# Moving the transposes of the merged branch output in the mixer from the tensor engine and PSUM to DMA transposes over 16-bit planes, with new semaphores and a reordered mixer tail

A Trainium2 kernel in raw Bass, reviewed for correctness before it was run.

## The reference

~~~python
import jax, jax.numpy as jnp
from jax import lax
import numpy as np
D_MODEL = 1024
BATCH = 1
SEQ = 256
DEPTH = 2
RET_HEADS = 4
RET_HEAD_DIM = D_MODEL // 8
D_RET = RET_HEADS * RET_HEAD_DIM
RET_CHUNK = 128
ROPE_BASE = 10000.0
POOL_WINDOWS = (2, 4, 8, 16)
POOL_GROUPS = 4
POOL_GROUP_DIM = D_MODEL // 8
D_POOL = POOL_GROUPS * POOL_GROUP_DIM
POOL_OUT_GROUP_DIM = D_MODEL // POOL_GROUPS
D_CONV = D_MODEL // 2
CONV_WIDTH = 31
D_FF = 2816
N_BRANCHES = 3
EPS = 1e-6
D_IN = 4 * D_RET + D_POOL + 2 * D_CONV + N_BRANCHES * D_MODEL
kernel_name = "hybrid_retention_pool_conformer_macaron"
def rmsnorm(x, g):
    xf = x.astype(jnp.float32)
    y = xf * lax.rsqrt(jnp.mean(xf * xf, axis=-1, keepdims=True) + EPS)
    return (y * g.astype(jnp.float32)).astype(x.dtype)
def layernorm(x, g, b):
    xf = x.astype(jnp.float32)
    mu = jnp.mean(xf, axis=-1, keepdims=True)
    var = jnp.mean(jnp.square(xf - mu), axis=-1, keepdims=True)
    y = (xf - mu) * lax.rsqrt(var + EPS)
    return (y * g.astype(jnp.float32) + b.astype(jnp.float32)).astype(x.dtype)
def swiglu_ffn(x, w_in, w_out):
    gate, up = jnp.split(x @ w_in, 2, axis=-1)
    return (jax.nn.silu(gate) * up) @ w_out
def rotary(x, cos, sin):
    half = x.shape[-1] // 2
    x1, x2 = x[..., :half], x[..., half:]
    return jnp.concatenate([x1 * cos - x2 * sin, x2 * cos + x1 * sin], axis=-1)
def retention(q, k, v, positions):
    in_dtype = q.dtype
    B, S, _ = q.shape
    H, dh, C = RET_HEADS, RET_HEAD_DIM, RET_CHUNK
    N = S // C
    q = q.astype(jnp.float32).reshape(B, S, H, dh)
    k = k.astype(jnp.float32).reshape(B, S, H, dh)
    v = v.astype(jnp.float32).reshape(B, S, H, dh)
    inv_freq = ROPE_BASE ** (-jnp.arange(dh // 2, dtype=jnp.float32) / (dh // 2))
    ang = positions.astype(jnp.float32)[..., None] * inv_freq
    cos = jnp.cos(ang)[:, :, None, :]
    sin = jnp.sin(ang)[:, :, None, :]
    q = rotary(q, cos, sin)
    k = rotary(k, cos, sin) * (dh ** -0.5)
    qc = q.reshape(B, N, C, H, dh)
    kc = k.reshape(B, N, C, H, dh)
    vc = v.reshape(B, N, C, H, dh)
    log_gamma = jnp.log1p(-(2.0 ** (-5.0 - jnp.arange(H, dtype=jnp.float32))))
    idx = jnp.arange(C, dtype=jnp.float32)
    diff = idx[:, None] - idx[None, :]
    decay_in = jnp.where(diff >= 0, jnp.exp(log_gamma[:, None, None] * jnp.maximum(diff, 0.0)), 0.0)
    scores = jnp.einsum('bnihd,bnjhd->bnhij', qc, kc) * decay_in
    inner = jnp.einsum('bnhij,bnjhe->bnihe', scores, vc)
    kv_decay = jnp.exp(log_gamma[:, None] * (C - 1 - idx))
    chunk_kv = jnp.einsum('bnjhd,hj,bnjhe->nbhde', kc, kv_decay, vc)
    chunk_decay = jnp.exp(log_gamma * C)[None, :, None, None]
    def step(state, kv):
        return state * chunk_decay + kv, state
    _, prev_states = lax.scan(step, jnp.zeros_like(chunk_kv[0]), chunk_kv)
    q_decay = jnp.exp(log_gamma[:, None] * (idx + 1.0))
    cross = jnp.einsum('bnihd,hi,nbhde->bnihe', qc, q_decay, prev_states)
    out = (inner + cross).reshape(B, S, H, dh)
    out = out * lax.rsqrt(jnp.mean(out * out, axis=-1, keepdims=True) + EPS)
    return out.reshape(B, S, D_RET).astype(in_dtype)
def pool_mixer(p, w_pool, pool_scale):
    B, S, _ = p.shape
    G = POOL_GROUP_DIM
    pf = p.astype(jnp.float32)
    csum = jnp.pad(jnp.cumsum(pf, axis=1), ((0, 0), (1, 0), (0, 0)))
    t = jnp.arange(S, dtype=jnp.float32)
    outs = []
    for gi, w in enumerate(POOL_WINDOWS):
        c = csum[:, :, gi * G:(gi + 1) * G]
        upper = c[:, 1:]
        lower = jnp.concatenate([jnp.zeros((B, w - 1, G), jnp.float32), c[:, :S - w + 1]], axis=1)
        count = jnp.minimum(t + 1.0, float(w))[None, :, None]
        pooled = (upper - lower) / count - pf[:, :, gi * G:(gi + 1) * G]
        outs.append(jnp.einsum('bsg,go->bso', pooled.astype(p.dtype), w_pool[gi]))
    return jnp.concatenate(outs, axis=-1) * pool_scale
def conv_module(c_in, conv_w, conv_b, ln_g, ln_b, w_conv_out):
    a, b = jnp.split(c_in, 2, axis=-1)
    u = a * jax.nn.sigmoid(b)
    u_pad = jnp.pad(u, ((0, 0), (CONV_WIDTH - 1, 0), (0, 0)))
    y = lax.conv_general_dilated(u_pad, conv_w[:, None, :], window_strides=(1,), padding='VALID',
                                 dimension_numbers=('NWC', 'WIO', 'NWC'),
                                 feature_group_count=D_CONV) + conv_b
    y = jax.nn.silu(layernorm(y, ln_g, ln_b))
    return y @ w_conv_out
def setup_inputs(seed: int = 0) -> dict:
    key = jax.random.key(seed)
    ks = jax.random.split(key, 24)
    f32 = jnp.float32
    L, D = DEPTH, D_MODEL
    def nrm(k, shape, scale):
        return jax.random.normal(k, shape, f32) * scale
    def gain(k, shape):
        return 1.0 + 0.05 * jax.random.normal(k, shape, f32)
    return {
        "x": jax.random.normal(ks[0], (BATCH, SEQ, D), f32),
        "positions": jnp.broadcast_to(jnp.arange(SEQ, dtype=jnp.int32)[None, :], (BATCH, SEQ)),
        "norm_ffn1": gain(ks[1], (L, D)),
        "w_ffn1_in": nrm(ks[2], (L, D, 2 * D_FF), D ** -0.5),
        "w_ffn1_out": nrm(ks[3], (L, D_FF, D), D_FF ** -0.5),
        "norm_mix": gain(ks[4], (L, D)),
        "w_in": nrm(ks[5], (L, D, D_IN), D ** -0.5),
        "gate_bias": nrm(ks[6], (L, N_BRANCHES * D), 0.02),
        "w_ret_out": nrm(ks[7], (L, D_RET, D), D_RET ** -0.5),
        "w_pool": nrm(ks[8], (L, POOL_GROUPS, POOL_GROUP_DIM, POOL_OUT_GROUP_DIM), POOL_GROUP_DIM ** -0.5),
        "pool_scale": gain(ks[9], (L, D)),
        "conv_w": nrm(ks[10], (L, CONV_WIDTH, D_CONV), CONV_WIDTH ** -0.5),
        "conv_b": nrm(ks[11], (L, D_CONV), 0.02),
        "conv_ln_g": gain(ks[12], (L, D_CONV)),
        "conv_ln_b": nrm(ks[13], (L, D_CONV), 0.02),
        "w_conv_out": nrm(ks[14], (L, D_CONV, D), D_CONV ** -0.5),
        "w_out": nrm(ks[15], (L, D, D), D ** -0.5),
        "norm_ffn2": gain(ks[16], (L, D)),
        "w_ffn2_in": nrm(ks[17], (L, D, 2 * D_FF), D ** -0.5),
        "w_ffn2_out": nrm(ks[18], (L, D_FF, D), D_FF ** -0.5),
        "norm_final": gain(ks[19], (D,)),
    }
def reference(x, positions, norm_ffn1, w_ffn1_in, w_ffn1_out, norm_mix, w_in, gate_bias,
              w_ret_out, w_pool, pool_scale, conv_w, conv_b, conv_ln_g, conv_ln_b, w_conv_out,
              w_out, norm_ffn2, w_ffn2_in, w_ffn2_out, norm_final):
    B, S, D = x.shape
    split_points = np.cumsum([D_RET, D_RET, D_RET, D_RET, D_POOL, 2 * D_CONV]).tolist()
    for l in range(DEPTH):
        x = x + 0.5 * swiglu_ffn(rmsnorm(x, norm_ffn1[l]), w_ffn1_in[l], w_ffn1_out[l])
        u = rmsnorm(x, norm_mix[l])
        proj = u @ w_in[l]
        q, k, v, g, p, c, gates = jnp.split(proj, split_points, axis=-1)
        y_ret = (retention(q, k, v, positions) * jax.nn.silu(g)) @ w_ret_out[l]
        y_pool = pool_mixer(p, w_pool[l], pool_scale[l])
        y_conv = conv_module(c, conv_w[l], conv_b[l], conv_ln_g[l], conv_ln_b[l], w_conv_out[l])
        gates = jax.nn.sigmoid(gates + gate_bias[l]).reshape(B, S, N_BRANCHES, D)
        merged = gates[:, :, 0] * y_ret + gates[:, :, 1] * y_pool + gates[:, :, 2] * y_conv
        x = x + merged @ w_out[l]
        x = x + 0.5 * swiglu_ffn(rmsnorm(x, norm_ffn2[l]), w_ffn2_in[l], w_ffn2_out[l])
    return rmsnorm(x, norm_final)
_drawn_inputs = setup_inputs
def setup_inputs(seed=0):
    import zlib
    import numpy as np
    out = dict(_drawn_inputs(seed))
    spreads = {}
    factors = {'gate_bias': 8.0, 'conv_b': 3.251, 'conv_ln_b': 7.02}
    for name, (base, spread) in spreads.items():
        noise = np.random.default_rng([zlib.crc32(name.encode()), seed]).standard_normal(out[name].shape)
        drawn = base * np.exp(spread * noise) if base else spread * noise
        out[name] = __import__('jax').numpy.asarray(drawn.astype(out[name].dtype))
    for name, factor in factors.items():
        out[name] = (out[name] * factor).astype(out[name].dtype)
    return out
~~~

## The kernel before

This version passed the check below.

Parts that the change does not touch are left out, as marked.

~~~python
from contextlib import ExitStack
import concourse.bass as bass
import numpy as np
from concourse import mybir
ALU = mybir.AluOpType
ACT = mybir.ActivationFunctionType
F32 = mybir.dt.float32
F32R = mybir.dt.float32r
BF16 = mybir.dt.bfloat16
I32 = mybir.dt.int32
U8 = mybir.dt.uint8
U16 = mybir.dt.uint16
P = 128
L = 2
D = 1024
S = 256
T = S // P
KT = D // P
F = 2816
FT = F // P
FB = F // 256
HEADS, DH = 4, 128
GROUPS = 4
CH = 4
TAPS = 31
PAD = TAPS - 1
NB = 512
EPS = 1e-6
ROPE_BASE = 10000.0
WINDOWS = (2, 4, 8, 16)
OUT_CHUNKS = [list(range(4)), [4, 5]] + [list(range(k, k + 4)) for k in range(6, FT, 4)]
FFN_CHUNKS = FB + len(OUT_CHUNKS)
MIX = FFN_CHUNKS
# ... lines 34 to 36 left out
CHUNKS = FFN2 + FFN_CHUNKS
HALVES = 2 * CHUNKS
ALL_HALVES = L * HALVES
HALF_AT = 2048
HALF = P * HALF_AT
W_IN_BLOCK = {M_A: 5, M_B: 6, M_Q: 0, M_K: 1, M_V: 2, M_G: 3, M_P: 4, M_GATE_POOL: 9,
              M_GATE_POOL + 1: 10, M_GATE_RET: 7, M_GATE_RET + 1: 8, M_GATE_CONV: 11,
              M_GATE_CONV + 1: 12}
POOLED, RET, CONV = 0, 1, 2
GATE_OF = {POOLED: 1, RET: 0, CONV: 2}
M_GATE = [M_GATE_POOL, M_GATE_RET, M_GATE_CONV]
M_BRANCH = [M_POOL, M_RET, M_CONV]
RAWS = 7
HIGHS = 5
FIRST = 4
QUARTERS = 4 * FIRST
HALF_SIZE = dict.fromkeys(range(CHUNKS), 2048)
HALF_SIZE[FB + 1] = HALF_SIZE[FFN2 + FB + 1] = 1024
HALF_SIZE[M_POOL] = 512
IN_BANK = {g: g % 2 for g in range(FB)}
# ... lines 57 to 61 left out
PAR_GAIN = {0: 0, 1: KT, 3: 2 * KT}
PAR_CONV_W = 3 * KT
PAR_CONV_B = PAR_CONV_W + CH * TAPS
PAR_LN_G = PAR_CONV_B + CH
PAR_LN_B = PAR_LN_G + CH
PARAMS = PAR_LN_B + CH
TWO_PI_PARTS = []
# ... lines 69 to 74 left out
ANGLES_READY = 1 + T + 2 + len(TWO_PI_PARTS) + 1
ROUND = 1.5 * 2.0 ** 23
PI_BELOW = 3.1415925
NORM_AT = {0: 0, 1: 1, 3: 2}
SEAM = {key: i for i, key in enumerate([(0, 1), (0, 3), (1, 0), (1, 1), (1, 3)])}
ADDS_BEFORE = {0: CHUNKS - 1, 1: MIX - 1, 3: FFN2 - 1}
def trunk(nc, x_in, positions, weights_in, gate_bias, pool_scale, norm_final, params, ident_in,
          inv_freq_in, decay_in, band_in, x_first_in, out):
    with ExitStack() as ctx:
        def sb(name, shape, dt=F32):
            return ctx.enter_context(nc.sbuf_tensor(name, shape, dt))
        def sem(name):
            return ctx.enter_context(nc.semaphore(name))
# ... lines 88 to 160 left out
        def planes(name, at):
            return nc.alloc_sbuf_tensor_at(name, [P, T, 2, HEADS, P], U16, offset=at)
        qk_planes = planes("qk_planes", qk_planes_at)
        qkT_planes = planes("qkT_planes", qk_planes_at + 4096)
        ret_planes = planes("ret_planes", ret_planes_at)
        retT_planes = planes("retT_planes", ret_planes_at + 4096)
        end[0] = max(end[0], ffn_end)
        bias = place("bias", [P, D])
        arena = sb("arena", [P, end[0] - arena_from], U8)
        merged = qk
        rot = st
        retT_whole = pin
        weighted = gates
        ysilu = v
        acc = ctx.enter_context(nc.psum_tensor("acc", [P, T, 2, NB], F32))
        tr = ctx.enter_context(nc.psum_tensor("tr", [P, 2, NB], F32))
        ret = ctx.enter_context(nc.psum_tensor("ret", [P, T, NB], F32))
        x_landed = [sem(f"x_landed{t}") for t in range(T)]
        x_first_landed = [sem(f"x_first_landed{k}") for k in range(KT)]
        ident_landed = sem("ident_landed")
        par_landed = sem("par_landed")
        pos_landed = sem("pos_landed")
        tables_landed = sem("tables_landed")
        raw_landed = [sem(f"raw_landed{i}") for i in range(RAWS)]
        first_landed = [sem(f"first_landed{i}") for i in range(QUARTERS)]
        bias_landed = sem("bias_landed")
# ... lines 187 to 229 left out
        ret_lo_ready = sem("ret_lo_ready")
        inner_done = sem("inner_done")
        head_sumsq_ready = sem("head_sumsq_ready")
        head_meansq_ready = sem("head_meansq_ready")
        head_eps_added = sem("head_eps_added")
        head_rs_ready = sem("head_rs_ready")
        ret_ready = sem("ret_ready")
        side_hi_ready = sem("side_hi_ready")
        conv_lo_ready = sem("conv_lo_ready")
        gate_ready = sem("gate_ready")
        merged_ret = sem("merged_ret")
        merged_all = sem("merged_all")
        ln_stats_ready = sem("ln_stats_ready")
        ln_mean_ready = sem("ln_mean_ready")
        ln_var_ready = sem("ln_var_ready")
        ln_rstd_ready = sem("ln_rstd_ready")
        ln_shift_ready = sem("ln_shift_ready")
        constants_set = sem("constants_set")
        setup_dve = sem("setup_dve")
        setup_act = sem("setup_act")
        warm_set = sem("warm_set")
        end_meansq_ready = sem("end_meansq_ready")
        end_eps_added = sem("end_eps_added")
        end_totalled = sem("end_totalled")
        end_rs_ready = sem("end_rs_ready")
# ... lines 255 to 258 left out
        PRODUCT = {}
        USE_OF_BANK = {}
        TURN = {}
# ... lines 262 to 268 left out
        def columns(n):
            return slice(n * NB, (n + 1) * NB)
        def bank(name):
            return tr[:, TURN[name] % 2, :]
        def first_x(k):
# ... lines 274 to 276 left out
        def loads(hf):
            return hf // RAWS + (hf % RAWS >= FIRST)
        def size(hf):
            return HALF_SIZE[hf // 2 % CHUNKS]
        def wait_half_used(e, hf):
# ... lines 282 to 284 left out
            elif second:
                e.wait_ge(mm_done, PRODUCT[l, g, 1, 1 if (l, g, 1, 1) in PRODUCT else 0])
            else:
                e.wait_ge(front_used, l * (CHUNKS - 1) + g + (g < M_POOL))
# ... lines 289 to 293 left out
        def wait_tr_full(e, name):
            e.wait_ge(tr_full, TURN[name] + 1)
        def wait_tr_taken(e, name):
            e.wait_ge(tr_taken[TURN[name] % 2], TURN[name] // 2 + 1)
        def load_first_x(e, k):
            if k == 0:
# ... lines 300 to 308 left out
        def _(pe):
# ... lines 310 to 312 left out
            def wait_acc_free(l, g, t, n, b):
                before = uses[t][b]
                USE_OF_BANK[l, g, t, n] = b, before
                uses[t][b] += 1
                pe.wait_ge(taken[t][b], before)
            def wait_tr_free(name):
                k = len(TURN)
                TURN[name] = k
                pe.wait_ge(tr_taken[k % 2], k // 2)
            def product(o, lhs, rhs, first, last):
                (a_hi, a_lo), (b_hi, b_lo) = lhs, rhs
# ... lines 324 to 326 left out
            def weights(hf, a, n):
                s = slice(a, a + n)
                return w_hi[:, hf % HIGHS, s], w_lo[:, hf % RAWS, s]
            def xT(k, t):
                return xT_hi[:, k, tokens(t)], xT_lo[:, k, tokens(t)]
            def in_block(l, g, t, norm=None, mid={}):
                b = IN_BANK[g]
                wait_acc_free(l, g, t, 0, b)
                for k in range(KT):
                    hf = l * HALVES + 2 * g + k // 4
                    if t == 0 and k % 4 == 0:
                        pe.wait_ge(lo_split, splits(hf))
                    if norm is not None and k % 4 == 0:
                        pe.wait_ge(x_lo_ready, piece(l, norm, t, k // 4) + 1)
                    mm = product(acc[:, t, b, :], xT(k, t), weights(hf, k % 4 * NB, NB),
                                 k == 0, k == KT - 1)
# ... lines 343 to 348 left out
            def first_blocks():
                for g in (0, 1):
# ... lines 351 to 353 left out
                    for k in range(KT):
                        w_high, w_low = weights(2 * g + k // 4, k % 4 * NB, NB)
                        if g == k == 0:
                            pe.wait_ge(first_x_hi, 1)
                        pe.wait_ge(first_hi, KT * g + k + 1)
                        for t in range(T):
                            nc.tensor.matmul(acc[:, t, b, :], xT_hi[:, k, tokens(t)], w_high,
                                             start=k == 0, stop=False)
                        if g == 0:
                            pe.wait_ge(first_x_lo, k + 1)
                        for t in range(T):
                            nc.tensor.matmul(acc[:, t, b, :], xT_lo[:, k, tokens(t)], w_high,
                                             start=False, stop=False)
                        pe.wait_ge(first_lo, KT * g + k + 1)
                        for t in range(T):
                            mm = nc.tensor.matmul(acc[:, t, b, :], xT_hi[:, k, tokens(t)], w_low,
# ... lines 370 to 374 left out
            def two_blocks(l, g, norm):
# ... lines 376 to 378 left out
                in_block(l, g + 1, 1)
            def wide(l, g, use, t, lhs, ks, first, last, mid={}):
                m = len(ks) // 2
                for n in (0, 1):
# ... lines 383 to 386 left out
                    for i, k in enumerate(ks):
                        hf = l * HALVES + 2 * g + i // m
                        if t == 0 and n == 0 and i % m == 0:
                            pe.wait_ge(lo_split, splits(hf))
                        mm = product(acc[:, t, b, :], lhs(k, t),
                                     weights(hf, i % m * D + n * NB, NB),
                                     first and i == 0, closed and i == len(ks) - 1)
                        if t == 1 and n == 1 and i == m - 1:
                            mm.then_inc(front_used, 1)
                        if i == len(ks) - 1 and (last or t == n == 1):
                            done(mm, (l, g, t, n if last else 0))
                        if (n, i) in mid:
                            mid[n, i]()
            def transpose4(name, sources):
                wait_tr_free(name)
                for i, s in enumerate(sources):
                    mm = nc.tensor.transpose(bank(name)[:, i * P:(i + 1) * P], s, ident)
                mm.then_inc(tr_full, 1)
            def turn_merged(l, t, c):
                pe.wait_ge(merged_all, l * 4 + 2 * t + c + 1)
                transpose4(("m", l, t, c), [merged[:, t, c, i * P:(i + 1) * P] for i in range(4)])
            def turn_y(l, t):
                if l == t == 0:
                    pe.wait_ge(ident_landed, 16)
                pe.wait_ge(conv_step, (l + 1) * CH * TAPS)
                transpose4(("y", l, t), [y[:, c, tokens(t)] for c in range(CH)])
            def turn_yn(l, i):
                for t in range(T):
                    wait_tr_taken(pe, ("y", l, t))
                transpose4(("yn", l, i), [pin[:, t, (2 * i + c) * P:(2 * i + c + 1) * P]
                                          for c in (0, 1) for t in range(T)])
            def hT(k, t):
                return hT_hi[:, k, tokens(t)], hT_lo[:, k, tokens(t)]
            def ffn(l, f, after):
                g0, norm = f * FFN2, 3 * f
                if l + f == 0:
                    first_blocks()
# ... lines 424 to 429 left out
                def step(i, t):
                    ks = OUT_CHUNKS[i]
                    if t == 0:
                        pe.wait_ge(hT_lo_ready, (2 * l + f) * FB + ks[-1] // 2 + 1)
                    if i == final and t == 1 and not after:
                        last_products(l, g0 + FB + i, ks)
# ... lines 436 to 448 left out
            def last_products(l, g, ks):
# ... lines 450 to 455 left out
                for part in (0, 1):
# ... lines 457 to 461 left out
                    done(mm, (l, g, 1, 1 + part))
            def side(k, t):
                return sideT_hi[:, k, tokens(t)], sideT_lo[:, k, tokens(t)]
            def pooled(l, i):
                name = ("pooled", l, i)
                if l == 0:
                    pe.wait_ge(tables_landed, 32)
                for t in range(T):
                    wait_acc_taken(pe, l, M_P, t)
                wait_tr_free(name)
                for c in (0, 1):
# ... lines 473 to 479 left out
            def scores(l, hd):
                name = ("scores", l, hd)
                pe.wait_ge(qk_whole, (l + 1) * 2 * T)
                wait_tr_free(name)
                nc.tensor.matmul(bank(name)[:, 0:S], qkT[:, 1, hd, 0:P], qkT[:, 0, hd, :],
                                 start=True, stop=True)
                nc.tensor.matmul(bank(name)[:, S:S + P], qkT[:, 1, hd, P:S], qkT[:, 0, hd, P:S],
                                 start=True, stop=True).then_inc(tr_full, 1)
            def inner(l, hd):
                wait_tr_taken(pe, ("scores", l, hd))
                for t in range(T):
                    wait_acc_taken(pe, l, M_V, t)
                s = slice(hd * P, (hd + 1) * P)
                nc.tensor.matmul(ret[:, 0, s], st[:, hd % 2, 0:P], v[:, 0, s],
# ... lines 494 to 496 left out
                nc.tensor.matmul(ret[:, 1, s], st[:, hd % 2, S:S + P], v[:, 1, s],
                                 start=False, stop=True).then_inc(inner_done, 1)
            def pool_product(l):
                for t in range(T):
                    for n in (0, 1):
# ... lines 502 to 504 left out
                        if t == 0:
                            pe.wait_ge(lo_split, splits(hf))
                        wait_tr_taken(pe, ("pooled", l, n))
                        for grp in (2 * n, 2 * n + 1):
                            c = (grp - 2 * n) * 256
# ... lines 510 to 512 left out
            def mixer(l):
# ... lines 514 to 535 left out
                in_block(l, M_GATE_RET + 1, 1)
                for t in range(T):
                    pe.wait_ge(ret_lo_ready, l * T + t + 1)
                    wide(l, M_RET, M_RET, t, side, range(4), True, True)
                in_block(l, M_GATE_CONV, 0)
                in_block(l, M_GATE_CONV, 1, mid={5: lambda: turn_y(l, 0), 7: lambda: turn_y(l, 1)})
                in_block(l, M_GATE_CONV + 1, 0)
                in_block(l, M_GATE_CONV + 1, 1, mid={2: lambda: turn_yn(l, 0),
                                                     3: lambda: turn_yn(l, 1)})
                pe.wait_ge(conv_lo_ready, l * 2 + 1)
                wide(l, M_CONV, M_CONV, 0, side, range(4), True, True,
                     {(0, 1): lambda: pe.wait_ge(conv_lo_ready, l * 2 + 2)})
                wide(l, M_CONV, M_CONV, 1, side, range(4), True, True,
                     {(0, 1): lambda: turn_merged(l, 0, 0), (1, 1): lambda: turn_merged(l, 0, 1)})
                wait_tr_taken(pe, ("m", l, 0, 0))
                wide(l, M_OUT, M_OUT, 0, xT, range(4), True, False,
                     {(0, 2): lambda: turn_merged(l, 1, 0), (1, 1): lambda: turn_merged(l, 1, 1)})
                wait_tr_taken(pe, ("m", l, 0, 1))
                wide(l, M_OUT + 1, M_OUT, 0, xT, range(4, 8), False, True)
                wait_tr_taken(pe, ("m", l, 1, 0))
                wide(l, M_OUT, M_OUT, 1, xT, range(4), True, False)
                wait_tr_taken(pe, ("m", l, 1, 1))
                wide(l, M_OUT + 1, M_OUT, 1, xT, range(4, 8), False, True)
            def keep_busy(n):
                warm = scale_row[:].bitcast(BF16)
                for _ in range(n):
                    nc.tensor.matmul(ret[:, 0, :], warm[:, 0:P], warm[:, 0:NB], start=True, stop=True)
            pe.wait_ge(warm_set, 1)
            keep_busy(10)
            for l in range(L):
                ffn(l, 0, (l, 1))
                mixer(l)
                ffn(l, 1, (l + 1, 0) if l + 1 < L else None)
        @block.sync
        def _(sp):
            def turn_h(l, f, b):
                at = (2 * l + f) * FB + b
                sp.wait_ge(h_split, T * (at + 1))
                sp.wait_ge(h_whole, at)
                sp.dma_start_transpose(hT_planes[:].rearrange("p a (g n) -> p (a g) n", n=P),
                                       h_planes[:].rearrange("p a k t n -> p (a k t n)")
                                       ).then_inc(h_turned, 16)
            def turn_x(l, norm, t, c):
                at = piece(l, norm, t, c)
                sp.wait_ge(x_split, at + 1)
                sp.wait_ge(x_joined, at)
                sp.dma_start_transpose(xT_planes[:].rearrange("p a (g n) -> p (a g) n", n=P),
                                       x_planes.rearrange("p a k n -> p (a k n)")
                                       ).then_inc(x_turned, 16)
            def turn_u(l, t):
                sp.wait_ge(u_split, l * T + t + 1)
                sp.dma_start_transpose(qkT_planes[:, t].rearrange("p a h n -> p (a h) n"),
                                       qk_planes[:, t].rearrange("p a h n -> p (a h n)")
                                       ).then_inc(u_turned[t], 16)
            def turn_qk(l, i, t):
                at = 2 * T * l + T * i + t
                sp.wait_ge(qk_split, at + 1)
                if at >= T:
                    sp.wait_ge(qk_whole, at - T + 1)
                sp.dma_start_transpose(qkT_planes[:, t].rearrange("p a h n -> p (a h) n"),
                                       qk_planes[:, t].rearrange("p a h n -> p (a h n)")
                                       ).then_inc(qk_turned[t], 16)
            def turn_ret(l, t):
                sp.wait_ge(ret_split, l * T + t + 1)
                sp.dma_start_transpose(retT_planes[:, t].rearrange("p a h n -> p (a h) n"),
                                       ret_planes[:, t].rearrange("p a h n -> p (a h n)")
                                       ).then_inc(ret_turned[t], 16)
            def half_in(hf):
                return weights_in[hf * HALF:(hf + 1) * HALF].rearrange("(p n) -> p n", p=P)
            for i in range(QUARTERS):
                if 3 <= i < KT:
                    load_first_x(sp, i)
                s = columns(i % 4)
                sp.dma_start(raw[:, i // 4, s], half_in(i // 4)[:, s]
                             ).then_inc(first_landed[i], 16)
            for t in range(T):
                sp.dma_start(x[:, t, :], x_in.rearrange("a (t p) d -> p (a t) d", p=P)[:, t, :]
                             ).then_inc(x_landed[t], 16)
            for hf in range(FIRST, ALL_HALVES):
                if hf >= RAWS:
                    wait_half_used(sp, hf - RAWS)
                n = size(hf)
                sp.dma_start(raw[:, hf % RAWS, 0:n], half_in(hf)[:, 0:n]
                             ).then_inc(raw_landed[hf % RAWS], 16)
                for at, norm in ((0, 0), (MIX, 1), (FFN2, 3)):
                    if (hf // HALVES, norm) in SEAM:
                        for ahead, t, c in ((2, 0, 0), (2, 0, 1), (3, 1, 0), (4, 1, 1)):
                            if hf % HALVES == 2 * at + ahead:
                                turn_x(hf // HALVES, norm, t, c)
                l, g = hf // HALVES, (hf % HALVES - RAWS - 1) // 2
                for f in (0, 1):
                    if hf % 2 == 0 and f * FFN2 <= g < f * FFN2 + FB:
                        turn_h(l, f, g - f * FFN2)
                for t in range(T):
                    if hf % HALVES == 2 * M_B + t + RAWS:
                        turn_u(l, t)
                    if hf % HALVES == 2 * M_K + RAWS:
                        turn_qk(l, 0, t)
                    if hf % HALVES == 2 * M_V + RAWS:
                        turn_qk(l, 1, t)
                    if hf % HALVES == 2 * M_POOL + 1 + RAWS:
                        turn_ret(l, t)
            for t in range(T):
                sp.wait_ge(out_ready[1], t + 1)
                sp.dma_start(out.rearrange("a (t p) d -> p (a t) d", p=P)[:, t, columns(1)],
                             weighted[:, t, columns(1)]).then_inc(stored, 16)
            sp.wait_ge(stored, 16 * 2 * T)
        @block.scalar
        def _(act):
# ... lines 645 to 647 left out
            def cast(hf):
                if hf >= ALL_HALVES:
                    return
                n = size(hf)
                act.wait_ge(raw_landed[hf % RAWS], 16 * loads(hf))
                if hf // 2 % CHUNKS == M_POOL:
                    act.wait_ge(pool_scaled, 2 * (hf // HALVES) + hf % 2 + 1)
# ... lines 655 to 658 left out
            def cast_first(i):
                hf, s = i // 4, columns(i % 4)
                act.wait_ge(first_landed[i], 16)
                nc.scalar.copy(w_hi[:, hf, s], raw[:, hf, s]).then_inc(first_hi, 1)
            def first_x_high(k):
                act.wait_ge(x_first_landed[k], 16)
                nc.scalar.activation(xT_hi[:, k, :], first_x(k), ACT.Copy, scale=x_first[:, k:k + 1]
                                     ).then_inc(x_hi_ready, 1)
            def wait_x(l, norm, t, c):
                if l == 0 and norm == 0:
                    act.wait_ge(x_landed[t], 16)
                elif norm == 0:
                    wait_acc_taken(act, l - 1, FFN2 + FB, t, c)
                else:
                    wait_acc_taken(act, l, FB if norm == 1 else M_OUT, t, c)
            def split_x(l, norm, t, c):
                wait_x(l, norm, t, c)
# ... lines 676 to 694 left out
            def split_h(l, f, b, t):
                at = (2 * l + f) * FB + b
                wait_acc_taken(act, l, f * FFN2 + b, t)
                act.wait_ge(h_turned, 16 * at)
                nc.scalar.copy(h_planes[:, :, :, t, :],
                               h[:, t, :].bitcast(U16).rearrange("p (k n a) -> p a k n", k=2, a=2)
                               ).then_inc(h_split, 1)
            def h_high(l, f, b):
                act.wait_ge(h_whole, (2 * l + f) * FB + b + 1)
                nc.scalar.copy(hT_hi[:, 2 * b:2 * b + 2, :], hT_whole[:]).then_inc(hT_hi_ready, 1)
            def silu(l, f, b, t):
                g = f * FFN2 + b
# ... lines 707 to 841 left out
            def ln_apply(l, t):
                name = ("y", l, t)
                act.wait_ge(ln_shift_ready, l + 1)
                nc.scalar.activation(pin[:, t, :], bank(name), ACT.Identity,
                                     bias=ln_shift[:, t:t + 1], scale=ln_rstd[:, t:t + 1]
                                     ).then_inc(tr_taken[TURN[name] % 2], 1)
            def conv_silu(l, i):
                name = ("yn", l, i)
                wait_tr_full(act, name)
                for c in (0, 1):
                    ch = 2 * i + c
                    a = nc.scalar.activation(
                        ysilu[:, i, c * S:(c + 1) * S], bank(name)[:, c * S:(c + 1) * S],
                        ACT.Silu, bias=par[:, l, PAR_LN_B + ch:PAR_LN_B + ch + 1],
                        scale=par[:, l, PAR_LN_G + ch:PAR_LN_G + ch + 1])
                a.then_inc(tr_taken[TURN[name] % 2], 1)
            def conv_high(l, i):
                wait_tr_taken(act, ("yn", l, i))
                nc.scalar.copy(sideT_hi[:, 2 * i:2 * i + 2, :],
                               ysilu[:, i, :].rearrange("p (k n) -> p k n", k=2)
                               ).then_inc(side_hi_ready, 1)
            def merged_high(l, t, c):
                name = ("m", l, t, c)
                wait_tr_full(act, name)
                nc.scalar.activation(xT_hi[:, 4 * c:4 * c + 4, tokens(t)],
                                     bank(name).rearrange("p (k n) -> p k n", k=4),
                                     ACT.Copy, scale=0.5).then_inc(x_hi_ready, 1)
            def mixer(l):
                def ahead(g):
                    return l * HALVES + 2 * g + 4
                act.wait_ge(rs_ready, l * 6 + 2 + 1)
                take(l, M_A, 0, ua[:, 0, :], scale=half_rs[:, 0:1])
                take(l, M_B, 0, ub[:, 0, :], ACT.Tanh, half_rs[:, 0:1])
                cast(ahead(M_A) + 1)
                split_u(l, 0)
                act.wait_ge(rs_ready, l * 6 + 2 + 2)
                take(l, M_A, 1, ua[:, 1, :], scale=half_rs[:, 1:2])
                cast(ahead(M_B))
# ... lines 880 to 938 left out
                cast(ahead(M_GATE_CONV) + 1)
                gate_tanh(l, CONV, 0, 0)
                cast(ahead(M_GATE_CONV + 1))
                gate_tanh(l, CONV, 0, 1)
                ln_apply(l, 0)
                ln_apply(l, 1)
                conv_silu(l, 0)
                conv_silu(l, 1)
                conv_high(l, 0)
                conv_high(l, 1)
                cast(ahead(M_GATE_CONV + 1) + 1)
                gate_tanh(l, CONV, 1, 0)
                gate_tanh(l, CONV, 1, 1)
                cast(ahead(M_CONV))
                merged_high(l, 0, 0)
                cast(ahead(M_CONV) + 1)
                merged_high(l, 0, 1)
                merged_high(l, 1, 0)
                cast(ahead(M_OUT))
                merged_high(l, 1, 1)
                seam(l, 3, ahead(M_OUT))
            cast_first(0)
            for k in range(1, KT):
                first_x_high(k)
                cast_first(k)
            for i in range(KT, QUARTERS):
                cast_first(i)
            for t in range(T):
                square(0, 0, t)
            cast(FIRST)
            for l in range(L):
                ffn(l, 0, (l, 1))
# ... lines 971 to 989 left out
            for n in (0, 1):
                wait_acc_taken(act, L - 1, FFN2 + FB, 0, n)
                last_square(0, columns(n), n)
            store(0)
            wait_acc_taken(act, L - 1, FFN2 + FB, 1, 0)
            last_square(1, columns(0), 0)
            for part in (0, 1):
# ... lines 997 to 1000 left out
        def _(dve):
# ... lines 1002 to 1004 left out
            x_high_count = [0]
            def sub(hf):
                if hf >= ALL_HALVES:
                    return
                n = size(hf)
                dve.wait_ge(hi_split, splits(hf))
                nc.vector.tensor_tensor(w_lo[:, hf % RAWS, 0:n], raw[:, hf % RAWS, 0:n],
                                        w_hi[:, hf % HIGHS, 0:n].bitcast(F32),
                                        ALU.subtract).then_inc(lo_split, 1)
            def sub_first(i):
                hf, s = i // 4, columns(i % 4)
                dve.wait_ge(first_hi, i + 1)
                nc.vector.tensor_tensor(w_lo[:, hf, s], raw[:, hf, s], w_hi[:, hf, s].bitcast(F32),
                                        ALU.subtract).then_inc(first_lo, 1)
            def first_x_low(k):
                if k == 0:
# ... lines 1021 to 1069 left out
            def h_low(l, f, b):
                dve.wait_ge(hT_hi_ready, (2 * l + f) * FB + b + 1)
                nc.vector.tensor_tensor(hT_lo[:, 2 * b:2 * b + 2, :], hT_whole[:],
                                        hT_hi[:, 2 * b:2 * b + 2, :].bitcast(F32),
                                        ALU.subtract).then_inc(hT_lo_ready, 1)
            def hidden(l, f, b, t):
                g = f * FFN2 + b
# ... lines 1077 to 1213 left out
            def scale_pool(l, n):
                hf = l * HALVES + 2 * M_POOL + n
                dve.wait_ge(scale_landed, 16 * (l + 1))
                dve.wait_ge(raw_landed[hf % RAWS], 16 * loads(hf))
                nc.vector.tensor_tensor(raw[:, hf % RAWS, 0:NB], raw[:, hf % RAWS, 0:NB],
                                        scale_row[:, columns(n)], ALU.mult
# ... lines 1220 to 1229 left out
            def side_low(l, name, s, k, at):
                dve.wait_ge(side_hi_ready, l * 6 + at)
                nc.vector.tensor_tensor(sideT_lo[s], bank(name).rearrange("p (k n) -> p k n", k=k),
                                        sideT_hi[s].bitcast(F32), ALU.subtract
                                        ).then_inc(tr_taken[TURN[name] % 2], 1)
            def ret_low(l, t):
                dve.wait_ge(side_hi_ready, l * 6 + 2 + t + 1)
                nc.vector.tensor_tensor(sideT_lo[:, :, tokens(t)],
                                        retT_whole[:, t, :].rearrange("p (h n) -> p h n", h=HEADS),
                                        sideT_hi[:, :, tokens(t)].bitcast(F32),
                                        ALU.subtract).then_inc(ret_lo_ready, 1)
            def decayed(l, hd):
                name = ("scores", l, hd)
# ... lines 1243 to 1251 left out
                nc.vector.tensor_tensor(st[:, hd % 2, S:S + P], bank(name)[:, S:S + P],
                                        decay[:, hd, 0:P], ALU.mult
                                        ).then_inc(tr_taken[TURN[name] % 2], 1)
            def retained(l, t):
                dve.wait_ge(head_rs_ready, l + 1)
# ... lines 1257 to 1262 left out
            def merge_first(l, t, n):
# ... lines 1264 to 1266 left out
                nc.vector.scalar_tensor_tensor(merged[:, t, n, :], gates[:, t, columns(n)], 1.0,
                                               acc[:, t, b, :], ALU.add, ALU.mult
                                               ).then_inc(taken[t][b], 1)
            def merge(l, br, t, n, done_sem):
                g = M_BRANCH[br]
                wait_product(dve, l, g, t, n)
                dve.wait_ge(gate_ready, l * 12 + 4 * br + 2 * n + t + 1)
                b = out_bank(n)
                gt = gates[:, t, columns(n)]
                nc.vector.scalar_tensor_tensor(gt, gt, 1.0, acc[:, t, b, :], ALU.add,
                                               ALU.mult).then_inc(taken[t][b], 1)
                wait_acc_taken(dve, l, g, t, n)
                if br == RET:
                    wait_acc_taken(dve, l, M_POOL, t, n)
                else:
                    dve.wait_ge(merged_ret, l * 4 + 2 * t + n + 1)
                m = merged[:, t, n, :]
                nc.vector.tensor_tensor(m, m, gt, ALU.add).then_inc(done_sem, 1)
            def merged_low(l, t, c):
                name = ("m", l, t, c)
                s = (slice(None), slice(4 * c, 4 * c + 4), tokens(t))
                x_high_count[0] += 1
                dve.wait_ge(x_hi_ready, x_high_count[0])
                nc.vector.scalar_tensor_tensor(
                    xT_lo[s], bank(name).rearrange("p (k n) -> p k n", k=4), 0.5,
                    xT_hi[s].bitcast(F32), ALU.mult, ALU.subtract
                ).then_inc(tr_taken[TURN[name] % 2], 1)
            def ln_stat(l, t):
                name = ("y", l, t)
                wait_tr_full(dve, name)
                nc.vector.bn_stats(ln_stats[:, t, :], bank(name)).then_inc(ln_stats_ready, 1)
            def ln_mean(l, t):
                dve.wait_ge(ln_stats_ready, l * T + t + 1)
                nc.vector.bn_aggr(ln_mean_var[:, t, :], ln_stats[:, t, :]
                                  ).then_inc(ln_mean_ready, 1)
            def ln_eps(l):
                dve.wait_ge(ln_mean_ready, l * T + T)
                nc.vector.tensor_scalar(ln_var, ln_mean_var[:, :, 1], EPS, None, ALU.add
                                        ).then_inc(ln_var_ready, 1)
# ... lines 1306 to 1309 left out
            def conv_low(l, i):
                s = (slice(None), slice(2 * i, 2 * i + 2), slice(None))
                dve.wait_ge(side_hi_ready, l * 6 + 4 + i + 1)
                nc.vector.tensor_tensor(sideT_lo[s],
                                        ysilu[:, i, :].rearrange("p (k n) -> p k n", k=2),
                                        sideT_hi[s].bitcast(F32),
                                        ALU.subtract).then_inc(conv_lo_ready, 1)
            def mixer(l):
                def subs(g):
# ... lines 1319 to 1392 left out
                    ln_stat(l, t)
                    ln_mean(l, t)
                ln_eps(l)
                gate_z(l, CONV, 0, 1)
                ln_shifts(l)
                subs(M_GATE_CONV + 1)
                gate_z(l, CONV, 1, 0)
                for i in (0, 1):
                    conv_low(l, i)
                gate_z(l, CONV, 1, 1)
                sub(l * HALVES + 2 * M_CONV + 3)
                merge(l, CONV, 0, 0, merged_all)
                merge(l, CONV, 0, 1, merged_all)
                sub(l * HALVES + 2 * M_CONV + 4)
                merged_low(l, 0, 0)
                merge(l, CONV, 1, 0, merged_all)
                merged_low(l, 0, 1)
                merge(l, CONV, 1, 1, merged_all)
                sub(l * HALVES + 2 * M_OUT + 3)
                merged_low(l, 1, 0)
                merged_low(l, 1, 1)
                sub(l * HALVES + 2 * M_OUT + 4)
                seam(l, 3, l * HALVES + 2 * M_OUT + 4)
            for k in range(KT):
                first_x_low(k)
                sub_first(k)
            for i in range(KT, QUARTERS):
                sub_first(i)
            sub(FIRST)
            for l in range(L):
                ffn(l, 0, (l, 1))
                mixer(l)
                ffn(l, 1, (l + 1, 0) if l + 1 < L else None)
            dve.wait_ge(bias_landed, 48 * L + 16)
            def weigh(t, s):
# ... lines 1428 to 1439 left out
            for n in (0, 1):
                add_next(L, 0, 0, n)
                wait_acc_taken(dve, L - 1, FFN2 + FB, 0, n)
                weigh(0, columns(n))
            dve.wait_ge(end_weighted, 2)
            scale_out(0)
            add_next(L, 0, 1, 0)
            wait_acc_taken(dve, L - 1, FFN2 + FB, 1, 0)
            weigh(1, columns(0))
            for part in (0, 1):
# ... lines 1450 to 1457 left out
        def _(pool):
# ... lines 1459 to 1480 left out
            def mixer(l):
                if l:
                    wait_gates_done(l - 1, CONV)
                    pool.wait_ge(pool_scaled, 2 * l)
                load_bias(l, POOLED)
# ... lines 1486 to 1508 left out
            for l in range(L):
# ... lines 1510 to 1520 left out
                norm_factor(l, 3)
            wait_gates_done(L - 1, CONV)
            pool.dma_start(bias[:], norm_final.rearrange("(o n) -> o n", o=1).broadcast_to([P, D])
                           ).then_inc(bias_landed, 16)
# ... lines 1525 to 1583 left out
def kernel(**inputs):
# ... lines 1585 to 1608 left out
    aps = [nc.dram_tensor(f"in_{name}", a.shape, mybir.dt.from_np(a.dtype),
                          kind="ExternalInput").ap() for name, a in arrays.items()]
    out = nc.dram_tensor("out", [1, S, D], F32, kind="ExternalOutput").ap()
# ... lines 1612 to 1615 left out
~~~

## The change

The mixer's merged output must be transposed before the output projection. Instead of four groups of tensor-engine transposes through the `tr` banks, ScalarE splits each float32 piece into two 16-bit planes in `ret_planes`, the SP queue transposes them by DMA into `retT_planes`, and VectorE joins them into `mT_whole` (the `pin` buffer). The high and low parts of `xT` are then made from `mT_whole`, and the tensor engine waits only on `merged_lo_ready`. This frees PE time and PSUM traffic between `M_CONV` and `M_OUT`, and reuses planes that are idle after the retention output.

~~~diff
--- before.py
+++ after.py
@@ -169,8 +169,9 @@
         arena = sb("arena", [P, end[0] - arena_from], U8)
         merged = qk
         rot = st
         retT_whole = pin
+        mT_whole = pin
         weighted = gates
         ysilu = v
         acc = ctx.enter_context(nc.psum_tensor("acc", [P, T, 2, NB], F32))
         tr = ctx.enter_context(nc.psum_tensor("tr", [P, 2, NB], F32))
@@ -238,8 +239,12 @@
         conv_lo_ready = sem("conv_lo_ready")
         gate_ready = sem("gate_ready")
         merged_ret = sem("merged_ret")
         merged_all = sem("merged_all")
+        merged_split = sem("merged_split")
+        merged_turned = [sem(f"merged_turned{c}") for c in (0, 1)]
+        merged_joined = sem("merged_joined")
+        merged_lo_ready = sem("merged_lo_ready")
         ln_stats_ready = sem("ln_stats_ready")
         ln_mean_ready = sem("ln_mean_ready")
         ln_var_ready = sem("ln_var_ready")
         ln_rstd_ready = sem("ln_rstd_ready")
@@ -401,11 +406,8 @@
                 wait_tr_free(name)
                 for i, s in enumerate(sources):
                     mm = nc.tensor.transpose(bank(name)[:, i * P:(i + 1) * P], s, ident)
                 mm.then_inc(tr_full, 1)
-            def turn_merged(l, t, c):
-                pe.wait_ge(merged_all, l * 4 + 2 * t + c + 1)
-                transpose4(("m", l, t, c), [merged[:, t, c, i * P:(i + 1) * P] for i in range(4)])
             def turn_y(l, t):
                 if l == t == 0:
                     pe.wait_ge(ident_landed, 16)
                 pe.wait_ge(conv_step, (l + 1) * CH * TAPS)
@@ -544,19 +546,13 @@
                                                      3: lambda: turn_yn(l, 1)})
                 pe.wait_ge(conv_lo_ready, l * 2 + 1)
                 wide(l, M_CONV, M_CONV, 0, side, range(4), True, True,
                      {(0, 1): lambda: pe.wait_ge(conv_lo_ready, l * 2 + 2)})
-                wide(l, M_CONV, M_CONV, 1, side, range(4), True, True,
-                     {(0, 1): lambda: turn_merged(l, 0, 0), (1, 1): lambda: turn_merged(l, 0, 1)})
-                wait_tr_taken(pe, ("m", l, 0, 0))
-                wide(l, M_OUT, M_OUT, 0, xT, range(4), True, False,
-                     {(0, 2): lambda: turn_merged(l, 1, 0), (1, 1): lambda: turn_merged(l, 1, 1)})
-                wait_tr_taken(pe, ("m", l, 0, 1))
-                wide(l, M_OUT + 1, M_OUT, 0, xT, range(4, 8), False, True)
-                wait_tr_taken(pe, ("m", l, 1, 0))
-                wide(l, M_OUT, M_OUT, 1, xT, range(4), True, False)
-                wait_tr_taken(pe, ("m", l, 1, 1))
-                wide(l, M_OUT + 1, M_OUT, 1, xT, range(4, 8), False, True)
+                wide(l, M_CONV, M_CONV, 1, side, range(4), True, True)
+                for t in range(T):
+                    for c in (0, 1):
+                        pe.wait_ge(merged_lo_ready, 4 * l + 2 * t + c + 1)
+                        wide(l, M_OUT + c, M_OUT, t, xT, range(4 * c, 4 * c + 4), c == 0, c == 1)
             def keep_busy(n):
                 warm = scale_row[:].bitcast(BF16)
                 for _ in range(n):
                     nc.tensor.matmul(ret[:, 0, :], warm[:, 0:P], warm[:, 0:NB], start=True, stop=True)
@@ -594,8 +590,13 @@
                     sp.wait_ge(qk_whole, at - T + 1)
                 sp.dma_start_transpose(qkT_planes[:, t].rearrange("p a h n -> p (a h) n"),
                                        qk_planes[:, t].rearrange("p a h n -> p (a h n)")
                                        ).then_inc(qk_turned[t], 16)
+            def turn_merged(l, t, c):
+                sp.wait_ge(merged_split, 4 * l + 2 * t + c + 1)
+                sp.dma_start_transpose(retT_planes[:, c].rearrange("p a h n -> p (a h) n"),
+                                       ret_planes[:, c].rearrange("p a h n -> p (a h n)")
+                                       ).then_inc(merged_turned[c], 16)
             def turn_ret(l, t):
                 sp.wait_ge(ret_split, l * T + t + 1)
                 sp.dma_start_transpose(retT_planes[:, t].rearrange("p a h n -> p (a h) n"),
                                        ret_planes[:, t].rearrange("p a h n -> p (a h n)")
@@ -613,17 +614,21 @@
                              ).then_inc(x_landed[t], 16)
             for hf in range(FIRST, ALL_HALVES):
                 if hf >= RAWS:
                     wait_half_used(sp, hf - RAWS)
-                n = size(hf)
+                l, n = hf // HALVES, size(hf)
                 sp.dma_start(raw[:, hf % RAWS, 0:n], half_in(hf)[:, 0:n]
                              ).then_inc(raw_landed[hf % RAWS], 16)
+                if hf % HALVES == 2 * FFN2:
+                    for t in range(T):
+                        for c in (0, 1):
+                            turn_merged(l, t, c)
                 for at, norm in ((0, 0), (MIX, 1), (FFN2, 3)):
                     if (hf // HALVES, norm) in SEAM:
                         for ahead, t, c in ((2, 0, 0), (2, 0, 1), (3, 1, 0), (4, 1, 1)):
                             if hf % HALVES == 2 * at + ahead:
                                 turn_x(hf // HALVES, norm, t, c)
-                l, g = hf // HALVES, (hf % HALVES - RAWS - 1) // 2
+                g = (hf % HALVES - RAWS - 1) // 2
                 for f in (0, 1):
                     if hf % 2 == 0 and f * FFN2 <= g < f * FFN2 + FB:
                         turn_h(l, f, g - f * FFN2)
                 for t in range(T):
@@ -859,13 +864,19 @@
                 wait_tr_taken(act, ("yn", l, i))
                 nc.scalar.copy(sideT_hi[:, 2 * i:2 * i + 2, :],
                                ysilu[:, i, :].rearrange("p (k n) -> p k n", k=2)
                                ).then_inc(side_hi_ready, 1)
+            def split_merged(l, t, c):
+                act.wait_ge(merged_all, 4 * l + 2 * t + c + 1)
+                act.wait_ge(merged_turned[c], 16 * (2 * l + t))
+                nc.scalar.copy(ret_planes[:, c],
+                               merged[:, t, c, :].bitcast(U16).rearrange("p (h n a) -> p a h n",
+                                                                         h=4, a=2)
+                               ).then_inc(merged_split, 1)
             def merged_high(l, t, c):
-                name = ("m", l, t, c)
-                wait_tr_full(act, name)
+                act.wait_ge(merged_joined, 4 * l + 2 * t + c + 1)
                 nc.scalar.activation(xT_hi[:, 4 * c:4 * c + 4, tokens(t)],
-                                     bank(name).rearrange("p (k n) -> p k n", k=4),
+                                     mT_whole[:, c, :].rearrange("p (k n) -> p k n", k=4),
                                      ACT.Copy, scale=0.5).then_inc(x_hi_ready, 1)
             def mixer(l):
                 def ahead(g):
                     return l * HALVES + 2 * g + 4
@@ -949,14 +960,18 @@
                 cast(ahead(M_GATE_CONV + 1) + 1)
                 gate_tanh(l, CONV, 1, 0)
                 gate_tanh(l, CONV, 1, 1)
                 cast(ahead(M_CONV))
+                split_merged(l, 0, 0)
+                split_merged(l, 0, 1)
                 merged_high(l, 0, 0)
+                split_merged(l, 1, 0)
                 cast(ahead(M_CONV) + 1)
+                split_merged(l, 1, 1)
                 merged_high(l, 0, 1)
                 merged_high(l, 1, 0)
+                merged_high(l, 1, 1)
                 cast(ahead(M_OUT))
-                merged_high(l, 1, 1)
                 seam(l, 3, ahead(M_OUT))
             cast_first(0)
             for k in range(1, KT):
                 first_x_high(k)
@@ -1281,17 +1296,21 @@
                 else:
                     dve.wait_ge(merged_ret, l * 4 + 2 * t + n + 1)
                 m = merged[:, t, n, :]
                 nc.vector.tensor_tensor(m, m, gt, ALU.add).then_inc(done_sem, 1)
+            def merged_join(l, t, c):
+                dve.wait_ge(merged_turned[c], 16 * (2 * l + t + 1))
+                dve.wait_ge(merged_lo_ready, 4 * l + 2 * t + c - 1 if l + t else 0)
+                nc.vector.tensor_copy(mT_whole[:, c, :].bitcast(U16)
+                                      .rearrange("p (h n a) -> p a h n", h=4, a=2),
+                                      retT_planes[:, c]).then_inc(merged_joined, 1)
             def merged_low(l, t, c):
-                name = ("m", l, t, c)
                 s = (slice(None), slice(4 * c, 4 * c + 4), tokens(t))
                 x_high_count[0] += 1
                 dve.wait_ge(x_hi_ready, x_high_count[0])
                 nc.vector.scalar_tensor_tensor(
-                    xT_lo[s], bank(name).rearrange("p (k n) -> p k n", k=4), 0.5,
-                    xT_hi[s].bitcast(F32), ALU.mult, ALU.subtract
-                ).then_inc(tr_taken[TURN[name] % 2], 1)
+                    xT_lo[s], mT_whole[:, c, :].rearrange("p (k n) -> p k n", k=4), 0.5,
+                    xT_hi[s].bitcast(F32), ALU.mult, ALU.subtract).then_inc(merged_lo_ready, 1)
             def ln_stat(l, t):
                 name = ("y", l, t)
                 wait_tr_full(dve, name)
                 nc.vector.bn_stats(ln_stats[:, t, :], bank(name)).then_inc(ln_stats_ready, 1)
@@ -1401,16 +1420,20 @@
                     conv_low(l, i)
                 gate_z(l, CONV, 1, 1)
                 sub(l * HALVES + 2 * M_CONV + 3)
                 merge(l, CONV, 0, 0, merged_all)
+                sub(l * HALVES + 2 * M_CONV + 4)
                 merge(l, CONV, 0, 1, merged_all)
-                sub(l * HALVES + 2 * M_CONV + 4)
+                merged_join(l, 0, 0)
                 merged_low(l, 0, 0)
                 merge(l, CONV, 1, 0, merged_all)
+                merge(l, CONV, 1, 1, merged_all)
+                merged_join(l, 0, 1)
                 merged_low(l, 0, 1)
-                merge(l, CONV, 1, 1, merged_all)
                 sub(l * HALVES + 2 * M_OUT + 3)
+                merged_join(l, 1, 0)
                 merged_low(l, 1, 0)
+                merged_join(l, 1, 1)
                 merged_low(l, 1, 1)
                 sub(l * HALVES + 2 * M_OUT + 4)
                 seam(l, 3, l * HALVES + 2 * M_OUT + 4)
             for k in range(KT):
~~~

## The check

The check is the build for the chip, then a run in the instruction-level simulator with its race detector on. The run must end, and the outputs must be finite and agree with the reference within bounds. The ways it can end:

A. it passes
B. a data race: two accesses to the same memory (SBUF, PSUM or DRAM) that nothing orders, a PSUM bank conflict among them
C. a semaphore race: a wait that different increments can meet, or an increment or clear that is not ordered with a wait and can change what the wait sees
D. deadlock or hang: instructions wait on each other for ever, whether the build finds the cycle, the simulator stops, or the run times out
E. NaN or inf turns up in an output or on the way
F. wrong values: finite, but they differ from the reference by more than the check allows
G. a read of memory that was never written or still holds another tile's data, or an access out of bounds
H. the build refuses the kernel: no space, an operand or instruction that the hardware rules do not allow, or a check of the builder such as low-precision accumulation
I. the chip stops the program with an error

## The review, before the run

The new pipeline per piece (l, t, c) is: `merge` (DVE), `split_merged` (ACT), `turn_merged` (SP DMA), `merged_join` (DVE), `merged_high` (ACT), `merged_low` (DVE), then `wide` on PE. `ret_planes`, `retT_planes` and `mT_whole` have one slot per c, so t=1 reuses the slot of t=0 in all three.

**`ret_planes[:, c]`.** ACT writes it and the DMA reads it. Reuse is guarded by `act.wait_ge(merged_turned[c], 16 * (2 * l + t))`. For l=0, t=1 that is 16, so the first DMA has finished. The earlier `turn_ret` read is far behind, through the retention join. Safe.

**`mT_whole[:, c]`.** DVE writes it; ACT and DVE read it. `merged_join` waits `merged_lo_ready` for `4 * l + 2 * t + c - 1`, which is 1 and 2 for l=0, t=1. `merged_low` itself waits for `merged_high` through `x_hi_ready`. The earlier `turn_yn` reads of `pin` finished before `conv_silu`, which precedes `split_merged` on ACT. Safe.

**`retT_planes[:, c]`.** The DMA writes it and `merged_join` reads it. `turn_merged` has a single wait: `sp.wait_ge(merged_split, 4 * l + 2 * t + c + 1)`. It never waits for `merged_joined`, whereas `turn_qk` guards the same kind of reuse with `sp.wait_ge(qk_whole, at - T + 1)`. Any protection must therefore come from ACT or DVE program order.
- c=0: `split_merged(l, 1, 0)` follows `merged_high(l, 0, 0)` on ACT, which waits `merged_joined` >= 4l+1. The join has read its slot before the second DMA. Safe.
- c=1: on ACT, `split_merged(l, 1, 1)` comes before `merged_high(l, 0, 1)`, so the wait for `merged_joined` >= 4l+2 comes too late. On DVE, `merge(l, CONV, 1, 1, merged_all)` comes before `merged_join(l, 0, 1)`, so `merged_all` reaching 4l+4 does not show that the join ran.
- With l=0: `merged_all` = 4 and `merged_turned[1]` = 16 release the split. It raises `merged_split` to 4, and SP starts writing `retT_planes[:, 1]`. DVE may still be reading that slot in `merged_join(0, 0, 1)`.
- The intervening `cast(ahead(M_CONV) + 1)` waits for a landed weight half and an old `w_hi` slot released by PE. Neither depends on that join.

In practice the join probably starts right after the merge, while the split and DMA start-up take longer, so values may come out right. Still, no semaphore orders the read before the overwrite. This deserves the least trust.

**Deadlock.** SP reaches the four turns after loading half `2 * FFN2`, whose slot wait is on half `2 * M_CONV - 1`, the second half of `M_GATE_CONV + 1`. No merged piece is needed for that. While SP is held, every half that the casts up to `ahead(M_OUT)` need has already been issued. On DVE, `sub(2 * M_CONV + 4)` pairs with a cast ahead of the splits, and `sub(2 * M_OUT + 3)` with one ahead of `split_merged(l, 1, 1)`. No cycle found.

**Semaphores.** Each new one has a single producing engine or queue. The two DMAs per layer on `merged_turned[c]` never overlap, because the second split waits for the first. The `merged_high` calls still raise `x_hi_ready` four times per mixer in the same order. Removing four `TURN` entries per layer keeps bank parity.

**`xT` and PE.** `merged_high` overwrites `xT_hi` only after `M_CONV` products, which follow every input block on PE. The `wide` order over `M_OUT` is unchanged, and each call waits for its own piece.

**Layout and numerics.** Split, 128-block transpose and join follow the retention path's pattern and give the old bank layout. Sixteen-bit integers pass exactly through an fp32 datapath. The 0.5 scale is kept in both parts.

**Placement.** The arena offsets are not shown. Buffers live in the convolution tail (`y`, `v`, `pin`) are finished before the first split, so an overlap with them would be ordered.

Chances: A 14%, B 76%, C 2%, D 3%, E 0.5%, F 2%, G 1%, H 1%, I 0.5%.
Forecast: B

## The result

The version failed with a data race.

~~~text
RaceCondition: Single-core race (core 0)
WRITE(retT_planes_74) without proper synchronization with prior op READ(retT_planes_74) which is DVE instruction #385, but this WRITE is only synchronized with DVE instructions through #384. The current op is SDMA packets on HWDGE queue of SP (qSPDynamicHW) engines 0,1,2,3,4,5,6,7,8,9,10,11,12,13,14,15 (#116 on engine 0).
Prior Instruction I-8909 : DVE TensorCopy wait:S[merged_lo_ready]>=0 out=[dt.uint16@pin_65_set+1024:[[2048, 128], [1, 2], [2, 512]]] in=[dt.uint16@retT_planes_74_set+1024:[[2048, 128], [1, 1024]]]  update:S[merged_joined]++1
Current Instruction I-5840 :  SP DmaTransposeAnt wait:S[merged_split]>=4 out=[dt.uint16@retT_planes_74_set+1024:[[2048, 128], [128, 8], [1, 128]]] in=[dt.uint16@ret_planes_73_set+1024:[[2048, 128], [1, 1024]]] tile_src_rows=16 tile_src_cols=128  update:S[merged_turned1]+=16
~~~

## The repair

A later version passed the same check. Against the failing version:

~~~diff
--- before.py
+++ after.py
@@ -587,18 +587,20 @@
                 at = 2 * T * l + T * i + t
                 sp.wait_ge(qk_split, at + 1)
                 if at >= T:
                     sp.wait_ge(qk_whole, at - T + 1)
                 sp.dma_start_transpose(qkT_planes[:, t].rearrange("p a h n -> p (a h) n"),
                                        qk_planes[:, t].rearrange("p a h n -> p (a h n)")
                                        ).then_inc(qk_turned[t], 16)
             def turn_merged(l, t, c):
                 sp.wait_ge(merged_split, 4 * l + 2 * t + c + 1)
+                if t:
+                    sp.wait_ge(merged_joined, 4 * l + c + 1)
                 sp.dma_start_transpose(retT_planes[:, c].rearrange("p a h n -> p (a h) n"),
                                        ret_planes[:, c].rearrange("p a h n -> p (a h n)")
                                        ).then_inc(merged_turned[c], 16)
             def turn_ret(l, t):
                 sp.wait_ge(ret_split, l * T + t + 1)
                 sp.dma_start_transpose(retT_planes[:, t].rearrange("p a h n -> p (a h) n"),
                                        ret_planes[:, t].rearrange("p a h n -> p (a h n)")
                                        ).then_inc(ret_turned[t], 16)
             def half_in(hf):
@@ -1293,19 +1295,20 @@
                 wait_acc_taken(dve, l, g, t, n)
                 if br == RET:
                     wait_acc_taken(dve, l, M_POOL, t, n)
                 else:
                     dve.wait_ge(merged_ret, l * 4 + 2 * t + n + 1)
                 m = merged[:, t, n, :]
                 nc.vector.tensor_tensor(m, m, gt, ALU.add).then_inc(done_sem, 1)
             def merged_join(l, t, c):
                 dve.wait_ge(merged_turned[c], 16 * (2 * l + t + 1))
-                dve.wait_ge(merged_lo_ready, 4 * l + 2 * t + c - 1 if l + t else 0)
+                if t:
+                    dve.wait_ge(merged_lo_ready, 4 * l + c + 1)
                 nc.vector.tensor_copy(mT_whole[:, c, :].bitcast(U16)
                                       .rearrange("p (h n a) -> p a h n", h=4, a=2),
                                       retT_planes[:, c]).then_inc(merged_joined, 1)
             def merged_low(l, t, c):
                 s = (slice(None), slice(4 * c, 4 * c + 4), tokens(t))
                 x_high_count[0] += 1
                 dve.wait_ge(x_hi_ready, x_high_count[0])
                 nc.vector.scalar_tensor_tensor(
                     xT_lo[s], mT_whole[:, c, :].rearrange("p (k n) -> p k n", k=4), 0.5,
~~~

## Which parts matter

Each of these was run through the same check:

- only the part of the repair at lines 596 to 596 (from `sp.dma_start_transpose(retT_planes[:, c].rearrange("p a h n -> p (a h)`) of the failing version: passed the check
- only the part of the repair at lines 1302 to 1302 (from `dve.wait_ge(merged_lo_ready, 4 * l + 2 * t + c - 1 if l + t else 0)`) of the failing version: failed with a data race, as before

## Why

The fault is that `turn_merged` overwrites a slot of `retT_planes` without waiting for the read of what the slot held. Its only wait is `sp.wait_ge(merged_split, 4 * l + 2 * t + c + 1)`. That wait shows the source, `ret_planes[:, c]`, is ready. By itself it does not cover the destination, `retT_planes[:, c]`, which both token blocks t=0 and t=1 use.

The tool text identifies the pair. The write waits `S[merged_split]>=4`, and 4 = 4·0 + 2·1 + 1 + 1, so it is l=0, t=1, c=1. The read waits `S[merged_lo_ready]>=0`, which `4 * l + 2 * t + c - 1 if l + t else 0` gives only for l=0, t=0. Its offset of 1024 uint16 elements is slot c=1, since one slot holds 2·4·128 elements. So the read is `merged_join(0, 0, 1)`.

The order of events is as follows.
1. The first DMA into slot 1 raises `merged_turned[1]` to 16. This releases two waits: `merged_join(0, 0, 1)` on DVE, and the reuse guard in `split_merged(0, 1, 1)` on ACT.
2. On DVE, `merge(l, CONV, 1, 1, merged_all)` stands before `merged_join(l, 0, 1)`. `merged_all` therefore reaches 4 without showing that the join ran.
3. On ACT, `split_merged(l, 1, 1)` stands before `merged_high(l, 0, 1)`, the call that would wait for `merged_joined` >= 2.
4. The split raises `merged_split` to 4, and SP may start the second DMA while DVE has yet to read the slot.

This fits the message: the write is ordered with DVE through #384, and the join is the next one, #385.

Slot 0 escapes because both engines use the other order. On ACT, `merged_high(l, 0, 0)` precedes `split_merged(l, 1, 0)`. On DVE, `merged_join(l, 0, 0)` precedes `merge(l, CONV, 1, 0, merged_all)`.

The part that removes the fault is the added `if t:` with `sp.wait_ge(merged_joined, 4 * l + c + 1)`. Run alone, it passed. DVE raises `merged_joined` in the order (0,0), (0,1), (1,0), (1,1), so for c=1 the value 4l+2 means the join of (t=0, c=1) has completed. The wait orders the read before the overwrite, so it cures the race and does not merely silence the check. It closes no cycle: that join depends on the t=0 DMA, which SP issued earlier.

The other part, in `merged_join`, is unrelated. Run alone, it failed as before. For t=1 the old and new values are equal, since 4l+2+c−1 = 4l+c+1. It only drops the wait for t=0, and that wait guards `mT_whole`, not `retT_planes`.

Putting `merged_join(l, 0, 1)` ahead of `merge(l, CONV, 1, 1, merged_all)` on DVE would also order this pair by the same chain as slot 0; not run. The evidence does not settle whether the failing version's values would have been right.

## On a chip

It could do harm: if DVE reaches the join late, the second DMA replaces t=0 data that the join has not yet read, and the output projection gets wrong values. The Trainium skill's architecture page says that engines run in parallel, synchronise only through semaphores, and that unsynchronised access to the same memory is a real hazard. No chip run is shown; the split and the DMA's start-up latency may let the join win in practice, but nothing guarantees it.

## The review in hindsight

The review was right on both the letter and the place. The deciding step was asking, for `retT_planes[:, c]`, which wait covers the destination, and finding that "It never waits for `merged_joined`, whereas `turn_qk` guards the same kind of reuse with `sp.wait_ge(qk_whole, at - T + 1)`."

It then traced the two slots separately. It cleared c=0 through the order on ACT, and showed that for c=1 both the ACT and the DVE order run the other way. The pair it worked out, `merged_split` at 4 against `merged_join(0, 0, 1)`, is the pair the tool named. It also did not let likely timing excuse the missing order.

One step was left implicit. It said protection must come from "ACT or DVE program order" without ruling out SP's own order. SP issues `turn_merged(l, 1, 0)` first, but that call rests on a split which implies only `merged_joined` >= 4l+1, so the conclusion stands.

## What to carry to other kernels

When a DMA stage is put between two compute stages, check two waits for it: one that the source is filled, and one that the destination's previous contents were read. A guard on the source buffer does not by itself cover the destination.

When slots are reused, trace each slot separately. Here one slot was ordered through the engines' program order combined with semaphore waits placed for other buffers, and the other was not, because a producer call had been placed ahead of the consumer call on both engines.
